# A change to a kernel

A Trainium2 kernel in Tile. Each change is traced through the code before it is run; then its result is given, and at the end why.

## The inputs

From the reference program:

~~~python
D_MODEL = 1024
BATCH = 1
SEQ = 512
DEPTH = 1
CHUNK = 128
A_GROUPS = 8
A_WIDTH = 1024
A_GROUP_DIM = A_WIDTH // A_GROUPS
N_HEADS = 8
N_KV_HEADS = 2
HEAD_DIM = 128
IDX_HEADS = 8
IDX_DIM = 64
TOPK_MAX = 256
Q_BLOCK = 128
ROPE_THETA = 500000.0
ROT_DIM = HEAD_DIM // 4
IDX_ROT_DIM = IDX_DIM // 4
D_FF = -(-8 * D_MODEL // (3 * 256)) * 256
EPS = 1e-6
NEG_INF = -1e30
IN_SIZES = (A_WIDTH, A_WIDTH, N_HEADS * HEAD_DIM, N_KV_HEADS * HEAD_DIM,
            N_KV_HEADS * HEAD_DIM, IDX_HEADS * IDX_DIM, IDX_DIM, IDX_HEADS,
            D_MODEL, D_MODEL)
IN_COLS = sum(IN_SIZES)
kernel_name = "hybrid_gated_gmlp_dsa_block"
_drawn_inputs = setup_inputs
def setup_inputs(seed: int = 0) -> dict:
    key = jax.random.key(seed)
    ks = jax.random.split(key, 24)
    f32 = jnp.float32
    nrm = lambda k_, shape, scale: jax.random.normal(k_, shape, f32) * scale
    d = D_MODEL
    x = jax.random.normal(ks[0], (BATCH, SEQ, d), f32)
    c = jax.random.normal(ks[1], (BATCH, d), f32)
    offset = jax.random.randint(ks[2], (BATCH, 1), 0, 1024, dtype=jnp.int32)
    positions = offset + jnp.arange(SEQ, dtype=jnp.int32)[None, :]
    return {
        "x": x,
        "c": c,
        "positions": positions,
        "w_ada": nrm(ks[3], (DEPTH, d, 6 * d), 0.5 * d ** -0.5),
        "b_ada": nrm(ks[4], (DEPTH, 6 * d), 0.02),
        "norm1_g": 1.0 + nrm(ks[5], (DEPTH, d), 0.02),
        "w_in": nrm(ks[6], (DEPTH, d, IN_COLS), d ** -0.5),
        "gmlp_ln_g": 1.0 + nrm(ks[7], (DEPTH, A_WIDTH), 0.02),
        "gmlp_ln_b": nrm(ks[8], (DEPTH, A_WIDTH), 0.02),
        "gmlp_w_s": nrm(ks[9], (DEPTH, A_GROUPS, CHUNK, CHUNK), 0.5 * CHUNK ** -0.5),
        "gmlp_b_s": 1.0 + nrm(ks[10], (DEPTH, A_GROUPS, CHUNK), 0.02),
        "idx_k_ln_g": 1.0 + nrm(ks[11], (DEPTH, IDX_DIM), 0.02),
        "idx_k_ln_b": nrm(ks[12], (DEPTH, IDX_DIM), 0.02),
        "w_proj_a": nrm(ks[13], (DEPTH, A_WIDTH, d), A_WIDTH ** -0.5),
        "w_proj_b": nrm(ks[14], (DEPTH, N_HEADS * HEAD_DIM, d), (N_HEADS * HEAD_DIM) ** -0.5),
        "w_out": nrm(ks[15], (DEPTH, d, d), d ** -0.5),
        "norm2_g": 1.0 + nrm(ks[16], (DEPTH, d), 0.02),
        "w_ffn_in": nrm(ks[17], (DEPTH, d, 2 * D_FF), d ** -0.5),
        "w_ffn_out": nrm(ks[18], (DEPTH, D_FF, d), D_FF ** -0.5),
        "final_norm_g": 1.0 + nrm(ks[19], (d,), 0.02),
    }
def setup_inputs(seed=0):
    import zlib
    import numpy as np
    out = dict(_drawn_inputs(seed))
    spreads = {}
    factors = {'b_ada': 2.858,
     'norm1_g': 8.0,
     'gmlp_ln_g': 8.0,
     'gmlp_ln_b': 8.0,
     'gmlp_b_s': 8.0,
     'idx_k_ln_g': 8.0,
     'idx_k_ln_b': 8.0,
     'norm2_g': 8.0,
     'final_norm_g': 2.837}
    for name, (base, spread) in spreads.items():
        noise = np.random.default_rng([zlib.crc32(name.encode()), seed]).standard_normal(out[name].shape)
        drawn = base * np.exp(spread * noise) if base else spread * noise
        out[name] = __import__('jax').numpy.asarray(drawn.astype(out[name].dtype))
    for name, factor in factors.items():
        out[name] = (out[name] * factor).astype(out[name].dtype)
    return out
~~~

## The kernel

This version passes the check below. Parts that the changes do not touch are left out, as marked.

~~~python
import math
from collections import deque
from contextlib import ExitStack
import concourse.bass as bass
import concourse.tile as tile
from concourse import mybir
from concourse._compat import with_exitstack
F32 = mybir.dt.float32
F32R = mybir.dt.float32r
I32 = mybir.dt.int32
AF = mybir.ActivationFunctionType
OP = mybir.AluOpType
AX = mybir.AxisListType
S = 512
D = 1024
# ... lines 16 to 24 left out
def _plan():
# ... lines 26 to 30 left out
    return {
        "w_in": [(k, 1, ((3072, 256), (2048, 512))) for k in range(8)]
# ... lines 33 to 45 left out
def block_kernel(ctx: ExitStack, tc: tile.TileContext, x, x_t, w_in,
# ... lines 47 to 49 left out
    T, V, A, P, SY = nc.tensor, nc.vector, nc.scalar, nc.gpsimd, nc.sync
    ctx.enter_context(tc.manual_schedule())
    tiny = ctx.enter_context(tc.tile_pool(name="tiny", bufs=1))
    base = ctx.enter_context(tc.tile_pool(name="base", bufs=1))
    psum = ctx.enter_context(tc.tile_pool(name="psum", bufs=1, space=bass.MemoryType.PSUM))
# ... lines 55 to 58 left out
        at, o = {}, 0
# ... lines 60 to 64 left out
    w_in, w_ffn_in, w_ffn_out = (packed(*a) for a in ((w_in, "w_in"), (w_ffn_in, "w_ffn_in"), (w_ffn_out, "w_ffn_out")))
    w_pa, w_pb, w_o = (packed(*a) for a in ((w_proj_a, "w_proj_a"), (w_proj_b, "w_proj_b"), (w_out, "w_out")))
    HOME = {f"S2_{k}": 192 * (1 - k % 2) for k in range(8)} | {"E2": 0, "E3": 192, "E4": 0, "E7": 192, "E1": 0}
    def at_line(pool, tag, dims, dt, name, off=0):
# ... lines 69 to 71 left out
        o = (off - HOME.get(tag, 0)) % 256 // 4
# ... lines 73 to 91 left out
    def add_w(src, kts, c0, n, lo=None, where=None):
        stream.append(dict(kind="w", src=src, kts=kts, c0=c0, n=n, lo=lo or V, where=where))
        wseq.append(len(stream) - 1)
        return len(stream) - 1
    def add_m(dma, fn, early=False, mid=True, deep=1):
        stream.append(dict(kind="m", fn=fn, dma=dma, early=early, mid=not early and mid, deep=deep))
        return len(stream) - 1
    def issue(i):
        e = stream[i]
        if e["kind"] == "m" and e["early"]:
            k = mrot[0]
            mrot[0] += 1
            raw = s2pair(k % 8, F32).rearrange("p a n -> p (a n)")
        elif i in last_raw:
            raw = last_raw[i]()
        elif e["kind"] == "m" and e["mid"]:
            k = e["mid"]
            raw = (vmid if k == "L" else mid).tile([128, 1024], F32, name="mraw", tag=k, bufs=1)
        else:
            raw = base.tile([128, 1024], F32, name="raw", tag="raw", bufs=RAWB)
        e["raw"] = raw
        if e["kind"] == "m":
            e["dma"](raw)
            return
        k0, nk, n = e["kts"][0], len(e["kts"]), e["n"]
        e["view"] = lambda t: t[:, :nk * n].rearrange("p (j n) -> p j n", j=nk)
        SY.dma_start(raw[:, :nk * n], e["src"](k0, nk, e["c0"] if isinstance(e["c0"], tuple) else ((e["c0"], n),)))
        if i in W1[2:7]:
            load_xt(W1.index(i) + 1)
# ... lines 121 to 140 left out
    def ensure(upto):
        upto = min(upto, len(stream) - 1, st["limit"] - 1)
        while True:
            for i in range(st["prep"], min(st["prep"] + 16, len(stream), st["limit"])):
                if "raw" in stream[i]:
                    continue
                if room(i):
                    issue(i)
# ... lines 149 to 154 left out
    def room(i):
# ... lines 156 to 161 left out
        if e["kind"] == "m" and e["mid"]:
            return len(pend) <= e["deep"] or e["mid"] in ("L", "k_hi") and len(pend) == 2 and pend[0]["kind"] != pend[1]["kind"]
        return sum(p["kind"] == "w" or not (p["early"] or p["mid"]) for p in pend) < RAWB
    def get(i, ahead=2):
        k = wseq.index(i)
        asked[0] += 1
        flush_rows(1)
        ensure(wseq[min(k + ahead, len(wseq) - 1)])
        return chunk[i]
# ... lines 171 to 178 left out
    mid = mid_stack.enter_context(tc.tile_pool(name="mid", bufs=1))
# ... lines 180 to 188 left out
    base.tile([128, 16], F32, name="fill")
    def s2pair(k, dt=F32R, name="s2"):
        return at_line(base, f"S2_{k}", (2, S), dt, f"{name}{k}")
    G1 = tiny.tile([128, 2, 8], F32, name="G1")
# ... lines 193 to 199 left out
    def flush_rows(age):
        while part_sum and part_sum[0][0] + age <= asked[0]:
            part_sum.pop(0)[1]()
    def mod_row(s, kt):
# ... lines 204 to 208 left out
        scale, init = ((1.0, bsh1), (n1c[:, k], bsc1), (1.0, bsh2), (n2c[:, k], bsc2), (1.0, bg1), (1.0, bg2))[s]
        whole = s > 1 or kt
        parts = [slice(0, D)] if whole else [slice(0, 512), slice(512, D)]
        sums = [init[:, k], o] if whole else [init[:, k], half_sum[:, s:s + 1], o]
        def dma(raw):
            for c in list(parts):
                SY.dma_start(raw[:, c], w_shsc[s * D + kt * 128:s * D + (kt + 1) * 128, c])
        def fn(raw, n=2):
            for c in [parts.pop(0) for _ in range(min(n, len(parts)))]:
                V.tensor_tensor_reduce(out=raw[:, c], in0=raw[:, c], in1=(csb if s > 1 else pc)[:, c], scale=scale,
                                       scalar=sums.pop(0), op0=OP.mult, op1=OP.add, accum_out=sums[0])
        return dma, fn
    def gate_out(g):
        V.transpose(gturn, gcol)
        rows = grow[g].rearrange("o (k b j) -> (o k) b j", b=4, j=32)
        for b in range(4):
            SY.dma_start(rows[:, b], gturn[32 * b + 8 * g:32 * b + 8 * g + 8])
    def gate_in(g):
        SY.dma_start(gate_b[1 + g], grow[g][0].partition_broadcast(128))
    gacc = dram.tile([128, D], F32, name="gacc")
    def gate1_row(kt):
        def dma(raw):
            SY.dma_start(raw, w_shsc[4 * D + kt * 128:4 * D + (kt + 1) * 128])
        def add(raw):
            if kt:
                P.dma_start(gacc, raw, accum_op=OP.add)
            else:
                P.dma_start(gacc, raw)
            if kt == 7:
                t0 = tick[0]
                for k, fn in ((2, lambda: gate_fold(64)), (4, lambda: gate_fold(32)), (6, gate_load), (8, gate_sum),
                              (8, lambda: gate_out(0)), (11, lambda: gate_in(0))):
                    sec_done.append((t0 + k, fn))
        def fn(raw):
            A.activation(raw, raw, AF.Copy, scale=ccol[:, kt:kt + 1])
            part_sum.append((asked[0], lambda: add(raw)))
        return dma, fn
    def gate_fold(n):
        P.dma_start(gacc[:n], gacc[n:2 * n], max_dma_last_dim=4096, accum_op=OP.add)
    def gate_load():
        gt.append(base.tile([128, 8, 32], F32, name="gt", tag="acc", bufs=2))
        for q in range(4):
            SY.dma_start(gt[0][32 * q:32 * q + 32], gacc[:32].rearrange("i (k q j) -> q i k j", q=4, j=32)[q])
    def gate_sum():
        t = base.tile([128, 8, 32], F32, name="gt", tag="acc", bufs=2)
        V.transpose(t.rearrange("p k j -> p (k j)"), gt[0].rearrange("p k j -> p (k j)"))
        V.tensor_reduce(gcol[:, 0:8], t, op=OP.add, axis=AX.X)
        V.tensor_add(gcol[:, 0:8], gcol[:, 0:8], bg1)
    def group(src, c0, n=256, K=8, mods=None, pool=False, where=None, nm=1, mraw="A2", deep=1):
        ids = []
        for k0 in range(0, K, 4):
            ids.append(add_w(src, list(range(k0, min(K, k0 + 4))), c0, n,
                             P if pool == 2 or pool and k0 % 8 == 0 else V, where.pop(0) if where else None))
            for _ in range(nm if isinstance(nm, int) else nm[k0 // 4]):
                m = next(mods, None) if mods is not None else None
                if m is not None:
                    add_m(*m, mid=mods is mm_ and (mraw.pop(0) if isinstance(mraw, list) else mraw), deep=deep)
        return ids
    W1M, W1 = [], []
    mods1 = [iter([mod_row(0, kt), mod_row(1, kt)]) for kt in range(8)]
    for c in "00w11w22w33w44w55w66w77w":
        if c == "w":
            W1.append(add_w(w_in, [len(W1)], ((3072, 256), (2048, 512)), 768, "later"))
        else:
            W1M.append(add_m(*next(mods1[int(c)]), True))
    W_Q = [group(w_in, 3584 + 256 * g) for g in range(2)]
    W_VKI = [add_w(w_in, kts, ((3328, 256), (4096, 72)), 328) for kts in ([0, 1, 2], [3, 4, 5], [6, 7])]
    W_Q += [group(w_in, 2048 + 256 * g) for g in range(2, 4)]
    def mods_mid():
        for k in (0, -1, 1, -2, 2, -3, 3, 4, 5, -4, 6, -5, 7):
            yield gate1_row(k) if k >= 0 else mod_row(2, -1 - k)
        for s, k0 in ((2, 5), (3, 0)):
            for kt in range(k0, 8):
                yield mod_row(s, kt)
    mm_ = mods_mid()
    W_GA, W_PA = {}, {}
    row_home = ["G1", "A2", "L", "A2", "G1", "G2", "L", "A1", "A2", "G1", "G2", "L", "G1"]
    for kind, g in (("a", 0), ("a", 1), ("p", 0), ("p", 1), ("a", 2), ("p", 2), ("a", 3), ("p", 3)):
        if kind == "a":
            W_GA[g] = group(w_in, 4168 + 256 * g, pool=2 * (g > 1), mods=mm_, nm=(1, int(g != 2)), mraw=row_home, deep=1 + int(g > 1))
# ... lines 289 to 298 stand in the diff
    mg = [mod_row(5, kt) for kt in range(8)]
    wh = ["E5", "E1", "E0", "E6"]
    W_F = [group(w_ffn_in, c, where=wh) for c in (0, DFF)]
    st["limit"] = len(stream)
    wsum = {n: dram.tile([11 * 128, 512], F32, name=f"wsum{n}") for n in (1, 2, 3, 4)}
    W_Z = {}
    def wsum_at(n, c):
        k = 1 + (c < 5)
        return wsum[n][256 * c:256 * c + 128 * k].rearrange("(p r) n -> p (r n)", r=k)
    def add_z(key):
        W_Z[key] = []
        for c in range(NZ):
            if key in wsum:
                src, k0, c0 = (lambda k0, nk, _, key=key, c=c: wsum_at(key, c)), 2 * c, 0
            else:
                src, k0, c0 = w_ffn_out, KZ[key[0]][2 * c], key[1] * 512
            W_Z[key].append(add_w(src, [k0, k0 + 1][:1 + (c < 5)], c0, 512,
                                  where=("S2_4", "S2_5") if (key, c) == ((1, 1), NZ - 1) else None))
    for key in ((0, 0), 1, 2, (1, 0), 3, 4, (1, 1)):
        add_z(key)
    sw1 = []
    def late_raw(k):
        if not sw1:
            sw1.append(sw(1, F32, "late").rearrange("p a n -> p (a n)"))
        return sw1[0][:, k * 1024:(k + 1) * 1024]
    for k in range(2):
        last_raw[W_Z[1, 1][3 + k]] = lambda k=k: late_raw(k)
    def wsum_steps():
        def step(c, *moves):
            def fn():
                for n, add, src in moves:
                    if isinstance(src, tuple):
                        src = w_ffn_out(KZ[src[0]][2 * c], 1 + (c < 5), ((512 * src[1], 512),))
                    else:
                        src = wsum_at(src, c)
                    if add:
                        P.dma_start(wsum_at(n, c), src, max_dma_last_dim=4096, accum_op=OP.add)
                    else:
                        P.dma_start(wsum_at(n, c), src, max_dma_last_dim=4096)
            return fn
        parts = [[step(c, *m) for m in (
            ((1, 0, (0, 0)), (3, 0, (0, 1))), ((1, 1, (0, 1)), (3, 1, (1, 1))), ((2, 0, 1),), ((2, 1, (1, 1)),),
            ((4, 0, 2),), ((4, 1, (1, 0)),))] for c in range(NZ)]
        order = sum(parts, [])
        return [fn for k in range(0, len(order), 4) for fn in order[k:k + 4] + [None]]
    wsteps = wsum_steps()
    def wstep():
        fn = wsteps.pop(0) if wsteps else None
        if fn:
            k = 20 + sum(w is not None for w in wsteps)
            t = sm[:, k:k + 1]
            A.activation(t, cols[:, 58:59], AF.Copy)
            P.tensor_copy(t, t)
            fn()
    assert next(mm_, None) is None
    sec_done = []
    tick = [0]
    xts = [mid.tile([128, 4, S], F32, name=f"xt{i}", tag=f"P{i}", bufs=1) for i in range(2)]
    def x_kt(kt):
        return xts[kt // 4][:, kt % 4]
    def load_xt(kt):
        SY.dma_start(x_kt(kt), x_t[kt * 128:(kt + 1) * 128, :])
    xt = []
    for i in range(4):
        t = base.tile([128, D], F32, name=f"x{i}", tag=f"X{i}", bufs=1)
        SY.dma_start(t, x[i * 128:(i + 1) * 128, :])
        xt.append(t)
    issue(W1M[0])
    issue(W1M[1])
    sm = tiny.tile([128, 64], F32, name="sm")
    mhalf = tiny.tile([128, 8], F32, name="mhalf")
    P.memset(mhalf, -0.5)
    A.activation(sm[:, 60:61], mhalf[:, 0:1], AF.Silu)
    A.activation(crow, crow, AF.Silu)
    V.tensor_copy(cols[:, 0:67], pack[:, 0:67])
    posi = pack[:, 67:195].bitcast(I32)
    P.tensor_copy(half_sum[:, 16:32], pack[:, 195:211])
    ccol = cols[:, 67:75]
    A.activation(ccol, pack[:, 211:219], AF.Silu)
    lng, lnb, wrow = half_sum[:, 16:24], half_sum[:, 24:32], gcol[:, 16:24]
# ... lines 379 to 386 left out
        return base.tile([128, 512], dt, name=name, tag="t512", bufs=3)
# ... lines 388 to 396 left out
    ch = chain.append
# ... lines 398 to 413 left out
    tab = {"i": mid.tile([128, 2, S], F32, name="tab_i", tag="G2", bufs=1),
           "q": mid.tile([128, 2, S], F32, name="tab_q", tag="G3", bufs=1)}
# ... lines 416 to 434 left out
    def run_chain(n):
        for _ in range(n):
            if chain:
                chain.pop(0)()
# ... lines 439 to 445 left out
    base.tile([128, D], F32, name="home", tag="gate", bufs=1)
    def sec_tasks(flush=False):
        tick[0] += 1
        while sec_done:
            if sec_done[0][0] >= tick[0] and not flush:
                break
            sec_done.pop(0)[1]()
    def sw(k, dt, name, off=0):
        n = 4 * S
# ... lines 455 to 466 left out
        A.activation(hfs[kt], v, AF.Identity, scale=g, bias=sh)
# ... lines 468 to 471 left out
    rb = mid.tile([128, S], F32, name="rb", tag="A0", bufs=1)
# ... lines 473 to 484 left out
        A.activation(junk, xt[i], AF.Square, accum_out=ss1[:, i:i + 1])
# ... lines 486 to 569 left out
    two.append(ctx.enter_context(tc.tile_pool(name="two", bufs=1, space=bass.MemoryType.PSUM)))
# ... lines 571 to 583 left out
    class Packed:
        def __init__(self, tag, srcs):
            self.srcs, self.rows = srcs, 32 * len(srcs)
            self.q = P if tag == "k" else SY
            self.d = [dram.tile([128, S], F32, name=f"pk{tag}{k}") for k in range(2)]
# ... lines 589 to 596 left out
        def fetch(self):
            t = at_line(base, "S2_4", (2, S), F32, "pk") if self.rows < 64 else mid.tile(
                [128, 2, S], F32, name="pk", tag="G0", bufs=1)
            self.a, self.b = t[:, 0], t[:, 1]
            for o, flip in ((self.a, 0), (self.b, 1)):
                for h in range(2):
                    k = self.rows * (h ^ flip)
                    src = self.d[0][k:k + self.rows]
                    if self.rows < 64:
                        src = src[None].to_broadcast([2, 32, S])
# ... lines 607 to 617 left out
    kf = mid.tile([128, 2, S], F32, name="kf", tag="A0", bufs=1)
    mid.tile([128, 16], F32, name="pad")
    qif = [mid.tile([128, 2, S], F32, name=f"qif{i}", tag=f"G{i}", bufs=1) for i in range(2)]
    qi_h = [s2pair(k, F32R, "qih") for k in (0, 1)]
    qi_l = [s2pair(k, F32R, "qil") for k in (2, 3)]
    qf = [base.tile([128, 2, S], F32, name=f"qf{g}", tag=f"X{g}", bufs=1) for g in range(4)]
# ... lines 624 to 650 left out
    def h_split(key):
        if key == "S1":
            t = [at_line(base, f"S2_{k}", (4, 256), F32R, "sh", 192) for k in (6, 7)]
        else:
            t = [(base if g == "gate" else vmid if g == "L" else mid).tile([128, 4, 256], F32R, name="sh", tag=g, bufs=1)
                 for g in {"S2": ("G0", "G1"), "S3": ("k_hi", "k_lo"), "S4": ("gate", "L")}[key]]
        SH[key] = tuple(t)
        split(*t, h_block(key))
    for n in (0, 1):
        mid.tile([128, 4, 256], F32, name="home", tag=("k_hi", "k_lo")[n], bufs=1)
    kk = []
    def k_tiles():
        kk.extend(mid.tile([128, 2, S], F32R, name=t, tag=t, bufs=1) for t in ("k_hi", "k_lo"))
# ... lines 664 to 675 left out
    vmid.tile([128, 1024], F32, name="home", tag="L", bufs=1)
    mid.tile([128, 32], F32, name="fill")
# ... lines 678 to 696 left out
    ki_t = mid.tile([128, 2, S], F32R, name="ki_t", tag="A3", bufs=1)
# ... lines 698 to 700 left out
    def ki_T():
        kp.append(bank(6, "kiT"))
        for tk in range(4):
            T.transpose(kp[0][:, tk * 128:(tk + 1) * 128], kin[:, tk], ident)
    def ki_a():
        p = kp[0]
        kr.append(mid.tile([128, S], F32, name="kr", tag="A1", bufs=1))
        A.activation(kr[0], p, AF.Identity, scale=igc, bias=ibc)
# ... lines 709 to 727 left out
    def idx_acc(u):
# ... lines 729 to 736 left out
        if h == 7:
            masks.append(i)
# ... lines 739 to 753 left out
    def run_bg(us):
        owed[0] += us
        while bg and owed[0] > 0:
            cost, fn = bg.popleft()
            fn()
            owed[0] -= cost
    def need_sco(i):
        while len(bg) > left.get(i, 99):
            bg.popleft()[1]()
    def opt_b(ids, K, rhs, banks, evac, per_chunk=None, post=None, midway=None, step=None, ahead=2, t0=0):
        pb = [bank(b, "pb") for b in banks]
        for i in ids:
            if per_chunk:
                per_chunk()
            hi, lo = get(i, ahead)
# ... lines 769 to 778 left out
            if i == W_PB[3][-1]:
# ... lines 780 to 795 left out
    def idx_accs():
        while masks:
            causal(masks.pop(), FILL)
        while iu[1] < iu[0]:
            idx_acc(units[iu[1]])
            iu[1] += 1
    def idx_mms(n):
        while iu[0] < 24 and n:
# ... lines 804 to 818 left out
    def q_tasks():
        s = qstep[0]
        qstep[0] += 1
        for fn in QT.get(s, []):
# ... lines 823 to 828 left out
    def vki():
        pv.extend(bank(b, f"pv{i}") for i, b in enumerate((4, 5, 2, 3)))
        for ci, i in enumerate(W_VKI):
            q_tasks()
            hi, lo = get(i)
# ... lines 834 to 854 left out
    def av_issue(g, *keys):
        for key in keys:
# ... lines 857 to 860 left out
                t = base.tile([128, 4, 256], F32, name="raw", tag="raw", bufs=RAWB)
            avr[g, key] = t
            SY.dma_start(t, av_src(g, {"T1": "B11", "T3": "B12"}.get(key, key)))
    def av_src(g, b):
        kh, ch = AVB[b]
        c0 = (1024, 1536, 0, 512)[g] + 256 * ch
        return w_in(4 * kh, 4, ((c0, 256),)).rearrange("p (j n) -> p j n", j=4)
# ... lines 868 to 878 left out
    st_limit, st["limit"] = st["limit"], W_GA[0][0]
# ... lines 880 to 904 left out
    def bias_a(*ms):
        for m in ms:
            A.activation(late["wr"][:, m], late["wr"][:, m], AF.Copy, scale=lnb[:, m:m + 1])
    def bias_b():
# ... lines 909 to 916 left out
    def ws_mask():
# ... lines 918 to 920 left out
    for i in (3, 2, 1):
        for _ in range(16):
            bg.append((0.2 + 0.15 * i, lambda i=i: topk_max(i)))
            bg.append((0.35 + 0.14 * i, lambda i=i: topk_replace(i)))
        bg.append((0.15 + 0.1 * i, lambda i=i: topk_end(i)))
# ... lines 926 to 940 left out
    def av_copy(dst, src):
        AV[dst] = bank(dst, "pav")
        A.activation(AV[dst], AV[src], AF.Copy, scale=-1.0)
    def av_keep(k):
        kept[k] = base.tile([128, 512], F32, name="ps", tag="acc", bufs=2)
        A.activation(kept[k], AV[k], AF.Copy)
    S2P, ub = {}, {}
    def av_out(g, k):
        th, ch = k // 2, k % 2
        if g > 1:
            t = 2 * (g - 2) + ch
            if t not in S2P:
                S2P[t] = s2pair(t, F32, "u")
                for m in range(2):
                    ub[2 * t + m] = S2P[t][:, m]
            A.activation(S2P[t][:, :, th * 256:(th + 1) * 256], AV[k].rearrange("p (e n) -> p e n", e=2),
                         AF.Gelu_apprx_tanh)
            return
        c = slice(g * 512 + ch * 256, g * 512 + ch * 256 + 256)
        A.activation(vg[th][:, :, c], AV[k].rearrange("p (e n) -> p e n", e=2), AF.Gelu_apprx_tanh)
    def av_add(k, op, src):
        op(AV[k], AV[k], kept[src])
    pq0, pkk, pq4 = packs["q0"], packs["k"], Packed("q4", qf[2:])
    nmr = sm[:, 32:36]
    def ln_mid():
        V.scalar_tensor_tensor(nmr, mva[:, :, 0], -1.0, rva, op0=OP.mult, op1=OP.mult)
    def ln_v2(tk):
        v = vg[tk // 2][:, tk % 2]
        A.activation(v, v, AF.Identity, scale=rva[:, tk:tk + 1], bias=nmr[:, tk:tk + 1])
    yT = {}
    mp, yv = {}, {}
    def mix_mm(m):
        p = mp[m] = bank(4 + m % 4, "mix")
        for n in range(4):
            T.matmul(p[:, n * 128:(n + 1) * 128], vg[n // 2][:, n % 2, m * 128:(m + 1) * 128], late["wmT"][:, m],
                     start=True, stop=True)
    def mix_ev(m):
        u, p = ub[m], mp[m]
        y = yv[m] = t512("y")
        V.scalar_tensor_tensor(y.rearrange("p (a n) -> p a n", a=4), p.rearrange("p (a n) -> p a n", a=4),
                               lng[:, m:m + 1], late["bsb"][:, m, None, :].to_broadcast([128, 4, 128]),
                               op0=OP.mult, op1=OP.add)
        V.tensor_mul(y, y, u)
        if m % 2:
            hi, lo = (s2pair(k + m // 2, F32R, "y") for k in (0, 4))
            for e in range(2):
                yT[m - 1 + e] = (hi[:, e], lo[:, e])
                split(hi[:, e], lo[:, e], yv[m - 1 + e])
    VT = {}
    def at_slot(s, *fns):
        VT.setdefault(s, []).extend(fns)
    for g in range(4):
        o = 7 * g
        if g:
            at_slot(o - 7, lambda g=g: av_issue(g, "T1", "B11"))
            at_slot(o - 5, lambda g=g: av_acc(g, "T1"))
            at_slot(o - 4, lambda g=g: av_issue(g, "T3"))
            at_slot(o - 3, lambda g=g: av_issue(g, "B22", "B21"))
            at_slot(o - 2, lambda g=g: av_w(g, "B11"), lambda g=g: av_acc(g, "T3"))
            at_slot(o - 1, lambda g=g: av_w(g, "T1"))
        at_slot(o, lambda g=g: av_sum(g, "T2"), lambda g=g: av_w(g, "T2"))
        at_slot(o + 1, lambda g=g: av_w(g, "B21"), lambda g=g: av_acc(g, "T4"))
        at_slot(o + 2, lambda g=g: av_w(g, "T3"))
        at_slot(o + 3, lambda g=g: av_w(g, "B22"))
        at_slot(o + 4, lambda g=g: av_w(g, "T4"))
    at_slot(0, pq0.gather, pq4.gather)
    at_slot(1, lambda: wn_load(0))
    at_slot(3, pkk.turn, wn_mask)
    at_slot(4, lambda: wn_sum(0))
    at_slot(5, pkk.put, lambda: wn_load(1))
    at_slot(7, pkk.scatter, wn_mask)
    at_slot(8, lambda: wn_sum(1))
    at_slot(9, wn_out)
    at_slot(9, lambda: ln_v(0, 0))
    at_slot(10, lambda: ln_v(1, 0))
    at_slot(11, lambda: ln_v(2, 0))
    at_slot(12, lambda: ln_v(3, 0))
    at_slot(14, wn_in)
    at_slot(15, lambda: ln_v(0, 1))
    at_slot(16, lambda: ln_v(1, 1))
# ... lines 1021 to 1029 stand in the diff
                  (23, 1.3), (24, 1.3), (25, 0.6)):
        at_slot(k, lambda us=us: run_bg(us))
    at_slot(26, lambda: ensure(W_GA[0][0]), lambda: mix_ev(0), pq0.fetch)
    at_slot(27, lambda: ensure(W_GA[0][1]), lambda: k_b(0))
    def av_post(g, p):
        if p == 0:
            av_copy(1, 0)
        elif p == 1:
            av_keep(3)
        elif p == 2:
            av_copy(2, 1)
        elif p == 3:
            av_out(g, 0)
            av_add(1, V.tensor_add, 3)
        elif p == 4:
            av_keep(2)
        elif p == 5:
            av_out(g, 1)
            av_add(3, V.tensor_sub, 2)
        else:
            av_out(g, 2)
    for s in range(29):
        if s:
            av_post(*divmod(s - 1, 7))
        for fn in VT.get(s, []):
            fn()
        if s % 7 == 6:
            av_out(s // 7, 3)
        if iu[1] < 24 or masks:
            idx_accs()
        if s == 28:
            break
        g = s // 7
        k, ka, kw, start = AVP[s % 7]
        if start:
            AV[k] = bank(k, "pav")
        (ah, al), (wh, wl) = av_lhs(ka), avw.pop((g, kw))
        for e in range(2):
            o = slice(e * 128, (e + 1) * 128)
            for j in range(4):
                a, w = (ah[:, j, o], al[:, j, o]), (wh[:, j], wl[:, j])
                if g > 1:
                    a, w = (wh[:, j, o], wl[:, j, o]), (ah[:, j], al[:, j])
                mm3(AV[k][:, e * 256:(e + 1) * 256], a, w, start and e + j == 0, j == 3, skip_group_check=True)
        idx_mms(2)
        if s in (24, 26, 27):
            mix_mm((24, 26, 27).index(s))
    gate_b[1] = base.tile([128, D], F32, name="gate1b", tag="gate", bufs=1)
    austep = [0, 0]
    MM = {0: [3, 4], 1: [5, 6], 2: [7]}
    EV = {0: [1, 2], 1: [3, 4], 2: [5, 6], 3: [7]}
    BG = {0: 0.0, 1: 0.0, 2: 0.0, 3: 0.5, 4: 2.2, 5: 3.4, 6: 5.0, 7: 3.8, 8: 5.0, 9: 3.2, 10: 4.0, 11: 3.8, 12: 3.6, 13: 4.2,
          14: 2.4, 15: 1.2}
    PT = {4: [pq0.turn], 5: [pq0.put], 6: [pq4.fetch, pq0.scatter], 9: [pq4.turn], 10: [pq4.put], 11: [pq4.scatter]}
    def au_post():
        for m in MM.get(austep[1], []):
            mix_mm(m)
        austep[1] += 1
    def au_tasks():
        s = austep[0]
        austep[0] += 1
        if s == 0:
            k_b(1)
        for m in EV.get(s, []):
            mix_ev(m)
        for fn in PT.get(s, []):
            fn()
        if s in (12, 13):
            at_split(s - 12)
        run_bg(BG.get(s, 4.6))
    aun = [(i, hp) for i in (3, 2, 1, 0) for hp in range(4)]
    AS = {}
    SCALE = 128 ** -0.5
    def at_split(u, apart=False):
        i, hp = aun[u]
        if i == 0:
            return lambda: None
        qh = mid.tile([128, 2, 128], F32R, name="qh", tag="qh", bufs=2)
        ql = mid.tile([128, 2, 128], F32R, name="ql", tag="ql", bufs=2)
        AS["q", u] = (qh, ql)
# ... lines 1110 to 1114 left out
    part = [mid.tile([128, 4, S], F32, name=f"part{i}", tag=f"P{i}", bufs=1) for i in range(2)]
    sig = {}
    def ga_evac(g):
        def ev(pb):
            sg = sig[g] = mid.tile([128, 2, S], F32, name="sg", tag="A0" if g in (1, 2) else "A3", bufs=1)
# ... lines 1120 to 1123 left out
    def pa_evac(g):
        def ev(pb):
# ... lines 1126 to 1131 left out
            else:
                pa_last.append(mul)
        return ev
    NU = len(aun)
    gbp, gbt, gbn = {}, {}, [0]
    S2B, yb = [], []
    NT = 4
    pd = [dram.tile([32, 4096], F32, name=f"pd{k}") for k in range(NT)]
    def at_qk(u):
# ... lines 1141 to 1143 left out
        for e in range(2):
            p = bank((4 if u < NT and u % 2 else 2) + e, "qk")
# ... lines 1146 to 1151 left out
    def at_soft_a(u):
# ... lines 1153 to 1155 left out
        k = u % 2 if u < NT else (u - NT + 2) % 3
        if k == 2:
            pt = [t512("pt"), t512("pt")]
        else:
            t = mid.tile([128, 2, S], F32, name="pt", tag=f"A{k}", bufs=1)
# ... lines 1161 to 1179 left out
        A.mul(pt[1][:, :n], pt[1][:, :n], mx[:, 7:8])
    def at_soft_b(u):
        i, hp = aun[u]
        n = (i + 1) * 128
        pt, mx = AS["p", u]
        if u >= NT + 5:
            V.reciprocal(mx[:, 6:8], mx[:, 4:6])
        for e in range(1 if u < NT + 5 else 2):
            V.tensor_scalar(pt[e][:, :n], pt[e][:, :n], mx[:, 6 + e:7 + e], None, op0=OP.mult)
    def at_turn(u):
        t = AS["t", u] = mid.tile([128, 4, 4, 2, 32], F32, name="tn", tag=f"G{2 + u % 2}", bufs=1)
        V.transpose(t.rearrange("p c k e j -> p e k c j"),
                    AS["w", u].rearrange("p e (k c j) -> p e k c j", c=4, j=32))
    def at_out(u):
        t = AS["t", u].rearrange("p c k e j -> p (c k) (e j)")
        to = pd[u].rearrange("a (m r x) -> r a m x", r=4, x=64)
        for r in range(4):
            SY.dma_start(to[r], t[32 * r:32 * r + 32])
    def at_in(u):
        t = AS["l", u] = (mid if u % 2 else vmid).tile([128, 1024], F32, name="ld", tag="G1" if u % 2 else "L", bufs=1)
        rows = pd[u].rearrange("a (c m) -> c a m", c=4)
        for c in range(4):
            P.dma_start(t[32 * c:32 * c + 32], rows[c])
    def th_tl(*tags):
        return [mid.tile([128, 4, 256], F32R, name=n, tag=t, bufs=1) for n, t in zip(("th", "tl"), tags)]
    def at_halves(u):
        th, tl = AS["t", u] = th_tl(*(("G2", "G3") if u else ("A2", "A3")))
        for k in (0, 2):
            o, ol = (x[:, k:k + 2].rearrange("p s n -> p (s n)") for x in (th, tl))
            t = AS["l", u][:, 256 * k:256 * k + 512]
            A.activation(o, t, AF.Copy)
            V.tensor_sub(ol, t, f(o))
    def at_T(u):
        i, hp = aun[u]
        pt, _ = AS["p", u]
        th, tl = AS["t", u] = th_tl("A2", "A3")
        ev = []
        for s0 in range(0, i + 1, 2):
            ns = min(2, i + 1 - s0)
            p = bank(4 + s0 // 2, "pT")
            for s in range(ns):
                for e in range(2):
                    T.transpose(p[:, (s * 2 + e) * 128:(s * 2 + e + 1) * 128],
                                pt[e][:, (s0 + s) * 128:(s0 + s + 1) * 128], ident)
            o, ol = (x[:, s0:s0 + ns].rearrange("p s n -> p (s n)") for x in (th, tl))
            ev.append((o, ol, p[:, :ns * 256]))
        for o, ol, p in ev:
            A.activation(o, p, AF.Copy)
            V.tensor_sub(ol, p, f(o))
    def at_pv(u):
        i, hp = aun[u]
        th, tl = AS["t", u]
        g = hp // 2
        p = bank(1 if u < NT else 0, "pv")
        for s in range(i + 1):
            mm3(p[:, :256], (v_hi[:, s, g * 128:(g + 1) * 128], v_lo[:, s, g * 128:(g + 1) * 128]),
                (th[:, s], tl[:, s]), s == 0, s == i)
        AS["o", u] = p[:, :256]
    def at_yb(u):
        i, hp = aun[u]
        o = slice(i * 128, (i + 1) * 128)
        yh, yl = S2B[hp][:, :, o], S2B[4 + hp][:, :, o]
        p = AS["o", u]
        if u < NT:
            yh, yl = (x.rearrange("p e (r j) -> p e r j", r=4) for x in (yh, yl))
            p = p.rearrange("p (r e j) -> p e r j", r=4, e=2)
        else:
            p = p.rearrange("p (e n) -> p e n", e=2)
        A.activation(yh, p, AF.Copy)
        V.tensor_sub(yl, p, f(yh))
    def gb_part(n, ahead=2):
        for k in range(gbn[0], min(gbn[0] + n, 32)):
            g, kt = divmod(k, 8)
            i = W_GB[g][kt // 4]
            hi, lo = get(i, ahead)
            if k % 2 == 0:
                sec_tasks()
            if kt == 0:
                gbp[g] = [bank(b, "pgb") for b in ((0, 1), (7, 6), (1, 7), (6, 1))[g]]
            for m in range(2):
                cc = slice(m * 128, (m + 1) * 128)
                mm3(gbp[g][m], (hi[:, kt % 4, cc], lo[:, kt % 4, cc]), hT[kt], kt == 0, kt == 7)
            if kt == 7:
                gbt[g] = mid.tile([128, 2, S], F32, name=f"gb{g}", tag=f"G{g}", bufs=1)
# ... lines 1264 to 1270 stand in the diff
        if s == 0:
            at_qk(0)
            at_split(2)
        pvs = [u for u in (s - 5, s - 3) if 0 <= u < NU and (u < NT) == (u == s - 5)]
        for u in pvs[-1:] if s >= NT + 3 else []:
            at_pv(u)
            at_yb(u)
        q = s + 1 if s + 1 < NT else s if s >= NT else NU
        if q < NU:
            at_qk(q)
        if s < NU:
            at_soft_a(s)
        if s == 2:
            pa_last[0]()
        if NT <= s - 2 < NU:
            at_T(s - 2)
        if 0 < s <= NU:
            at_soft_b(s - 1)
        if 2 <= s < NT + 2:
            at_in(s - 2)
        if 1 <= s < NT + 1:
            at_turn(s - 1)
            at_out(s - 1)
        n = s + 3 if s + 1 < NT else s + 2
        low = at_split(n, True) if n < NU and s != NT - 1 else lambda: None
# ... lines 1296 to 1302 stand in the diff
            at_yb(s - 5)
        gb_part(GBN[s] - (GBN[s] // 2 if s - 5 in range(NT) else 0))
        if s - 4 in range(NT):
            at_halves(s - 4)
    pa_step = [0]
    def pa_tasks():
        au_tasks()
        at_step(pa_step[0])
        pa_step[0] += 1
    def ga(g):
        opt_b(W_GA[g], 8, hT, nbanks(), ga_evac(g), au_tasks, au_post)
    def pa(g):
        opt_b(W_PA[g], 8, yT, nbanks() if g < 3 else (6, 7), pa_evac(g), au_tasks if g < 3 else pa_tasks, au_post)
    for g in (0, 1):
        ga(g)
    for g in (0, 1):
        pa(g)
    for g in (2, 3):
        ga(g)
        pa(g)
    S2B.extend(s2pair(k, F32R, "yb") for k in range(8))
    yb.extend((S2B[m // 2][:, m % 2], S2B[4 + m // 2][:, m % 2]) for m in range(8))
    for s in range(2, NU + 3):
        at_step(s)
    for g in range(4):
        A.activation(gbt[g], gbt[g], AF.Sigmoid)
    for i in range(4):
        xt[i] = base.tile([128, D], F32, name=f"xr{i}", tag=f"X{i}", bufs=1)
        P.dma_start(xt[i], x[i * 128:(i + 1) * 128, :])
    mT, om, ow, oraw = {}, {}, {}, {}
    omw, mtw = [], []
    OM = {"A11": 0, "S1": 1, "S2": 2, "A12": 3, "S3": 0, "S4": 1, "A22": 2}
    OW = {"B11": ("k_lo", "A3"), "T1": ("v_hi", "v_lo"), "T2": ("G0", "G1"), "T4": ("k_lo", "A3")}
    def o_issue(*which):
        for name, kh, h, tag in (("B11", 0, 0, "A1"), ("B12", 0, 1, "A0"), ("B22", 1, 1, "A2"), ("B21", 1, 0, "k_hi")):
            if name not in which:
                continue
            t = oraw[name] = mid.tile([128, 2, S], F32, name="oraw", tag=tag, bufs=1)
            SY.dma_start(t.rearrange("p j n -> p (j n)"), w_o(2 * kh, 2, ((h * 512, 512),)))
    def o_w(key, src):
        if key in OW:
            ow[key] = tuple((vmid if t[0] == "v" else mid).tile([128, 2, S], F32R, name="ow", tag=t, bufs=1)
                            for t in OW[key])
        else:
            ow[key] = tuple(base.tile([128, 2, S], F32R, name=t, tag=t, bufs=3) for t in ("hi", "lo"))
        split(*ow[key], oraw[src])
    def o_sub(o, a, b):
        V.tensor_sub(oraw[o], oraw[a], oraw[b])
    def m_block(key):
        k, th = {"A11": (0, 0), "S2": (0, 0), "S3": (0, 0), "A21": (0, 1), "S1": (0, 1), "S4": (0, 1),
                 "A12": (2, 0), "A22": (2, 1)}[key]
        return part[0][:, k:k + 2, th * 256:(th + 1) * 256]
    def o_m(key):
        if not omw:
            omw.extend(sw(2 * e, F32R, f"om{e}") for e in range(2))
        om[key] = tuple(t[:, OM[key]].rearrange("p (a n) -> p a n", a=2) for t in omw)
        split(*om[key], m_block(key))
    def o_sum(key):
        if key == "S1":
            V.tensor_add(m_block("S1"), m_block("A21"), m_block("A22"))
        else:
            a, b = {"S2": ("S1", "A11"), "S4": ("A12", "S2"), "S3": ("A22", "S2")}[key]
            V.tensor_sub(m_block(key), m_block(a), m_block(b))
    def m_low(k0):
        for k in (k0, k0 + 1):
            V.tensor_sub(mT[k][1], part[1][:, k % 4], f(mT[k][0]))
    def pb_evac(g):
        def ev(pb):
            for m in range(2):
                k = 2 * g + m
                t, o = t512("mg"), part[k // 4][:, k % 4]
                V.tensor_mul(t, pb[m], gbt[g][:, m])
                V.tensor_add(o, o, t)
                if k >= 4:
                    if not mtw:
                        mtw.extend(sw(1 + 2 * e, F32R, f"mt{e}") for e in range(2))
                    mT[k] = tuple(t[:, k - 4] for t in mtw)
                    if g < 3:
                        A.activation(mT[k][0], o, AF.Copy)
            if g == 2:
                m_low(4)
        return ev
    O_STEPS = [[lambda: o_w("B11", "B11")],
               [lambda: o_sub("B11", "B12", "B11")],
               [lambda: o_w("T1", "B11")],
               [lambda: o_sub("B11", "B22", "B11"), lambda: o_sub("B12", "B22", "B12")],
               [lambda: o_issue("B21"), lambda: o_sum("S1"), lambda: o_w("T2", "B11")],
# ... lines 1390 to 1392 left out
    def o_step():
        for fn in O_STEPS.pop(0):
# ... lines 1395 to 1398 left out
    for g in range(4):
        opt_b(W_PB[g], 8, yb, ((2, 3), (0, 1), (6, 7), (0, 1))[g], pb_evac(g), None, None, None, o_step,
# ... lines 1401 to 1406 left out
    def resid_v(p, c0, n, slot, tk, gate, between=lambda: None):
# ... lines 1408 to 1430 left out
    def norm2_T(half):
# ... lines 1432 to 1441 left out
        for k2 in range(4):
# ... lines 1443 to 1455 left out
            low.append(lambda a=lo, b=hf, c=hi: V.tensor_sub(a, b, f(c)))
# ... lines 1457 to 1459 left out
    def s_issue(q):
# ... lines 1461 to 1465 left out
        for kh in range(2):
# ... lines 1467 to 1469 left out
                t = ffn[0].tile([128, 4, 2, 128], F32, name="raw", tag="F0" if q > 0 else "E5", bufs=1)
            else:
                t = base.tile([128, 4, 2, 128], F32, name="raw", tag="raw", bufs=RAWB)
            SY.dma_start(t.rearrange("p j a n -> p (j a n)"), w_ffn_in(4 * kh, 4, ((c0, 256),)))
            sraw[q].append(t)
# ... lines 1475 to 1482 left out
    def s_prep(q):
# ... lines 1484 to 1488 left out
        def a0():
            if q == -1:
                saw.append(sw(1, F32R, "sa", 32))
            d["A"] = tuple(base.tile([128, 4, 128], F32R, name="sa", tag="acc", bufs=2) if q == -2 else
                           saw[0][:, 2 * (q % 2) + e].rearrange("p (j n) -> p j n", j=4) for e in range(2))
# ... lines 1494 to 1497 left out
            V.tensor_sub(d["A"][1], A11, f(d["A"][0]))
# ... lines 1499 to 1565 left out
    ffn.append(ctx.enter_context(tc.tile_pool(name="ffn", bufs=1)))
# ... lines 1567 to 1626 left out
    def gtile(m):
        if m not in gq:
            n = 4 if m < 20 else 2
            t = (sw((2, 3, 0)[m // 4], F32, "gq") if m < 12 else
                 ffn[0].tile([128, n, S], F32, name="gq", tag=("E5", "E6", "F1")[(m - 12) // 4], bufs=1))
# ... lines 1632 to 1661 left out
    def last_load(k):
        if not mgr:
            t = ffn[0].tile([128, 2, 1024], F32, name="mraw", tag="E6", bufs=1)
# ... lines 1665 to 1681 left out
    def a_hi(key, c):
        h = (ZA[key] + (None,))[c]
        if c == 3:
            if not zl:
                zl.append(at_line(base, "S2_3", (4, 256), F32R, "zl"))
            k = 2 * (("A11", "S1", "S2", "A12", "S3", "A22", "S4").index(key) % 2)
            t = (zl[0][:, k:k + 1], zl[0][:, k + 1:k + 2])
        elif c == 2:
            t = at_line(base if h[0] == "S" else ffn[0], h, (4, 256), F32R, "za")
            t = (t[:, 0:2], t[:, 2:4])
        elif h[0] == "S":
# ... lines 1693 to 1746 left out
    for q in range(-2, NQ):
# ... lines 1748 to 1755 left out
        if q == NQ - 2:
            for i in W_Z[0, 0][:2]:
                issue(i)
# ... lines 1759 to 1779 left out
        while left:
            left.pop(0)()
# ... lines 1782 to 1810 left out
        left.append(lambda fn=out_direct, p=R[2]: fn(1, p))
# ... lines 1812 to 1816 left out
        if q in (9, 13, NQ - 2):
            a_sum("S1", {9: 0, 13: 2}.get(q, 1))
# ... lines 1819 to 1851 left out
    def zprod(k, ka, kw, start, tasks, ahead=2):
# ... lines 1853 to 1855 left out
        for c, i in enumerate(W_Z[kw][:len(tasks)]):
            w = get(i, ahead if c == NZ - 1 else 2)
            for fn in tasks[c]:
                fn()
            late.append((c, w))
# ... lines 1861 to 1886 left out
    def outs_left():
        while left:
            left.pop(0)()
    fng = []
    def load_fng():
        fng.append(ffn[0].tile([128, D], F32, name="fng", tag="E0", bufs=1))
        P.dma_start(fng[0], rows_bcast(final_norm_g, D))
    sq = []
    def res_(tk, h, g=True):
        def fn():
            sq.append(resid_v((Z[h] if tk < 2 else Z[2 + h])[tk % 2], 512 * h, 512, h, tk, gate_b[2]))
# ... lines 1898 to 1900 left out
    def sq_():
        while sq:
            sq.pop(0)()
# ... lines 1904 to 1932 left out
    ch = [get(i, 2 - k) for k, i in enumerate(ids)]
# ... lines 1934 to 1960 left out
_INS = ["x", "x_t", "w_in", "gmlp_w_s", "gmlp_w_n", "gmlp_b_s",
# ... lines 1962 to 1969 left out
def kernel(**inputs):
# ... lines 1971 to 1996 left out
    for name in _INS:
        a = _np.ascontiguousarray(given[name])
        arrays[f"in_{name}_dram"] = a
        args.append(nc.dram_tensor(f"in_{name}_dram", a.shape, _mybir.dt.from_np(a.dtype), kind="ExternalInput").ap())
    for i, (shape, dtype) in enumerate(_OUTS):
        dt = _mybir.dt.from_np(_np.dtype(dtype))
        args.append(nc.dram_tensor(f"out_{i}_dram", shape, dt, kind="ExternalOutput").ap())
# ... lines 2004 to 2008 left out
~~~

## The check

Each version is built for the chip and then run in the instruction-level simulator with its race detector on. The run must end, and the outputs must be finite and agree with the reference within bounds. A version can fail by a data race, a semaphore race, a deadlock, NaN or inf, wrong values, a read of memory that it has not written, or a refusal by the build. The simulator fills memory that was never written with NaN and refuses most reads of bytes that still belong to an earlier tile. Tile gives a tile its slot at its first write; tiles of one tag take their slots in the order in which the code first writes them, while other ready work may be reordered; a deadlock over slots is found when the kernel is built. The race detector takes semaphore waits and drains, with what follows from them, as order. Queue order serves between TensorE's matmuls and transposes, except in the row-tile case below; on another engine it does not order a compute instruction's write after an earlier compute instruction's read, whatever the distance. It also counts as data races, when nothing orders them, two engines on one PSUM bank and 32-partition quadrant, reads included; two matmuls from different row tiles of one tiling mode into one bank and quadrant; and two Pool instructions in which different Q7 cores both read or both write the same 16 partitions, the cores being counted from each operand's start partition. A wait on an engine's compute instruction covers its earlier compute instructions. Most reads of SBUF or PSUM bytes last written under another tensor's name are refused, padding included.

## Change 1, to the kernel above

~~~diff
--- before.py
+++ after.py
@@ -289,10 +289,10 @@
         else:
             W_PA[g] = group(w_pa, 256 * g, pool=2, mods=mm_, nm=(1, int(g in (0, 2))), mraw=row_home,
                             deep=1 + int(g > 0))
-    W_GB = [group(w_in, 5192 + 256 * g, pool=2 * (g == 1), mods=mm_, mraw=False, nm=((0, 0), (0, 0), (0, 1), (1, 1))[g]) for g in range(4)]
+    W_GB = [group(w_in, 5192 + 256 * g, pool=2 * (g == 1), mods=mm_, mraw=False, nm=((0, 0), (0, 0), (0, 1), (2, 1))[g]) for g in range(4)]
     for i in W_GB[1]:
         stream[i]["lo"] = V
-    W_PB = [group(w_pb, 256 * g, mods=mm_, mraw=["L", "k_hi"] * 2 if g < 2 else ["L", "L"], nm=((2, 2), 1, 1, 0)[g])
+    W_PB = [group(w_pb, 256 * g, mods=mm_, mraw=["L", "k_hi"] * 2 if g < 2 else ["L", "L"], nm=((1, 2), 1, 1, 0)[g])
             for g in range(4)]
     W_O = [add_w(w_o, [k0, k0 + 1], 512 * h, 512, V, where) for h, k0, where in
            ((0, 4, ("S2_0", "S2_1")), (0, 6, ("S2_4", "S2_5")), (1, 4, ("S2_2", "S2_3")), (1, 6, ("S2_6", "S2_7")))]
@@ -1021,9 +1021,9 @@
     at_slot(17, lambda: ln_v(2, 1), load_ws, lambda: bias_a(0, 1, 2))
     at_slot(18, lambda: ln_v(3, 1), lambda: rstd(rva, mva[:, :, 1], 4, 1.0), load_bs, lambda: bias_a(3, 4, 5))
     at_slot(19, ln_mid, lambda: ln_v2(0))
-    at_slot(20, lambda: issue(W_GA[0][0]), lambda: bias_a(6, 7))
+    at_slot(20, ws_mask, lambda: issue(W_GA[0][0]), lambda: bias_a(6, 7))
     at_slot(21, lambda: ln_v2(1))
-    at_slot(22, lambda: ln_v2(2), ws_mask, bias_b)
+    at_slot(22, lambda: ln_v2(2), bias_b)
     at_slot(23, lambda: ln_v2(3))
     at_slot(25, lambda: issue(W_GA[0][1]))
     for k, us in ((9, 0.5), (10, 0.5), (11, 0.5), (12, 0.3), (13, 0.5), (15, 0.6), (16, 0.6), (17, 0.6), (19, 1.2), (20, 0.6),
@@ -1264,7 +1264,7 @@
                 for m in range(2):
                     A.activation(gbt[g][:, m], gbp[g][m], AF.Copy)
         gbn[0] += n
-    GBN = [0, 0, 3, 3, 3, 2, 2, 2, 1, 2, 2, 2, 2, 2, 2, 2, 1, 1, 0]
+    GBN = [0, 0, 4, 4, 3, 2, 2, 2, 1, 1, 2, 2, 2, 2, 2, 1, 1, 1, 0]
     def at_step(s):
         if 1 <= s <= NT + 5:
             at_inv(s - 1)
@@ -1296,7 +1296,7 @@
         if s < NU:
             at_exp(s)
         low()
-        run_bg({2: 0.5, 3: 0.5, 4: 0.9, 5: 0.9, 6: 1.8, 7: 1.8}.get(s, 0))
+        run_bg({0: 2.0, 1: 0.5, 5: 0.5, 6: 1.8, 7: 1.8}.get(s, 0))
         if s - 5 in range(NT):
             gb_part(GBN[s] // 2)
             at_pv(s - 5)
~~~

### Trace

1. The hunks in order.
   - `W_GB` group 3: `nm` goes from (1,1) to (2,1), one more gate row in a `raw` buffer.
   - `W_PB` group 0: `nm` goes from (2,2) to (1,2), which reorders rows in tags `L` and `k_hi`.
   - `ws_mask` moves from slot 22 to slot 20.
   - `GBN` is redistributed. It steers PSUM banks 0, 1, 6 and 7 through `gb_part`.
   - The `run_bg` budget changes inside `at_step`.

2. Row count. Is `mm_` still exhausted for `assert next(mm_, None) is None`? `mods_mid` yields 13 + 3 + 8 = 24. `W_GA` takes 2+2+1+2 = 7 and `W_PA` 2+1+2+1 = 6, which uses the 13 entries of `row_home`. `W_GB` now takes 0+0+1+3 = 4 and `W_PB` 3+2+2+0 = 7. The sum is 24, so the assertion holds.

3. Tags in the stream. Group 0 of `W_PB` pops L, then k_hi and L, from a list of four, so no pop fails. The order is now w, L, w, k_hi, L. A `get` of `W_GB[3][1]` prepares up to the second `W_PB[0]` chunk, which lies before the k_hi row, so no k_hi row is consumed there. `L` was last used by `at_in(2)` and `at_halves(2)`, at step 6. The extra row in `raw` is bounded by the `< RAWB` test in `room`. No fault follows from these lines.

4. `ws_mask`. `load_ws` is in slot 17, before slot 20, and the readers of `late["wmT"]` are the `mix_mm` calls from slot 24. The body of `ws_mask` is left out, so its operands cannot be judged; the printed order keeps load, mask, matmul.

5. `GBN` total: 4+4+3+2+2+2+1+1 = 19, five twos make 29, three ones make 32. All four groups of eight are consumed.

6. Which k falls in which step? New, cumulative after each step: s2 4, s3 8, s4 11, s5 13, s6 15, s7 17, s8 18, s9 19. Old: s2 3, s3 6, s4 9, s5 11, s6 13, s7 15, s8 16, s9 18. Group 0 (banks 0, 1) now runs k=0..7 in steps 2 and 3, before the first `at_pv(0)` at step 5 takes bank 1. Group 1 (banks 7, 6) starts at step 4, after `pa_last[0]()` at step 2. These are sound.

7. Group 2 has banks (1, 7), allocated at k=16 by `gbp[g] = [bank(b, "pgb") ...]`. Does this meet `p = bank(1 if u < NT else 0, "pv")`? With NT = 4, `at_pv(u)` for u = 0..3 runs at steps 5..8, between the two halves of `gb_part`.
   - Step 7, new: `gb_part(1)` does k=15 and evacuates group 1; `at_pv(2)` uses bank 1 and `at_yb(2)` reads it; the second call, `GBN[7] - 1` = 1, does k=16. That opens group 2 in bank 1 with `kt == 0`.
   - Step 8, new: `GBN[8]` = 1, so the first half is 0; `at_pv(3)` then takes bank 1 for its first matmul; only afterwards comes k=17.
   - Old: step 8 did `at_pv(3)` and then k=15; k=16 came in step 9, after the last use of bank 1 by u < NT.

8. Consequence. The `pgb` tile in bank 1 is still needed by the matmuls of k=17..23 and by the evacuation at `kt == 7`; k=23 is reached in step 12. The psum pool has `bufs=1`. `bank` itself is left out, but its first argument selects a bank, and distinct live tiles do not share one. The `pv` tile of u=3 therefore waits for the release of `pgb`, while the matmuls that lead to that release stand behind it in TensorE's program order under `tc.manual_schedule()`. `tc.manual_schedule()` keeps TensorE's instructions in the order written, so nothing can overtake the waiting one. This is a cycle, not a delay.

9. Would the accumulation merely be overwritten instead? That would need `bank` to hand out the same bytes without slot tracking; the names and the pool declaration point to tiles. Wrong values would be the second possibility.

10. The rest. In step 12 k=23 closes group 2 and k=24 opens group 3 in (6, 1); bank 1 is then evacuated first in code order, and the `pv` of u >= NT is in bank 0. The `run_bg` change moves indexing work only; its body shows no new resource. The cycle at bank 1 between steps 7 and 8 holds on every schedule, and the build is forecast to report a deadlock over slots.

Verdict before the run: it deadlocks (chance of passing: 4 in 100).

### Result

The version deadlocked.

~~~text
DeadlockException: Deadlock detected!
Tile raw_3576 (needed by I-3577, InstDMACopy from kernel.py::215) is waiting for a slot of tag 'raw' (without tag= or offset=, a tile's tag is its name) of pool 'base' (bufs=3); all of that tag's slots are held by raw_3253, raw_3321, raw_3408.
Tile xr0_4079 (needed by I-4080, InstDMACopy from kernel.py::1331) is waiting for a slot of tag 'X0' of pool 'base' (bufs=1); all of that tag's slots are held by qf0_604.
Tile gb1_3557 (needed by I-3558, InstActivation from kernel.py::1265) is waiting for a slot of tag 'G1' of pool 'mid' (bufs=1); all of that tag's slots are held by ld_3370.
Tile pgb_3584 (needed by I-3586, InstMatmult from kernel.py::84) is waiting for a slot of tag 'b1' of pool 'psum' (bufs=1); all of that tag's slots are held by pv_3560.
If the tiles on a line above must be live at the same time, raise bufs= for their tag or give some of them another tag.
  line 2004, in kernel: with _tile.TileContext(nc) as tc:
~~~

## Trying a fix

`gb1_3557` waits for `G1`, held by `ld_3370`. `at_in(3)` loads that tile in step 5, and only `at_halves(3)`, at the end of step 7, releases it. The new `GBN` reaches 15 by step 6, so `gb_part(1)` in step 7 does k=15 and evacuates group 1 into `G1` first. ScalarE then waits ahead of its own copies in `at_yb(2)` and `at_halves(3)`; `pgb_3584` therefore waits for `pv_3560`, and the `raw` and `X0` lines likely follow. The old sum put k=15 in step 8. Behind this stands the `b1` cycle of trace step 8: k=16 precedes `at_pv(3)`. A repair through `GBN` can keep the total at 32, hold k=15 until step 8 and k=16 until after `at_pv(3)`. Only `GBN` orders both, so its entries 6 to 9 are shifted.

~~~diff
--- before.py
+++ after.py
@@ -1265,5 +1265,5 @@
                     A.activation(gbt[g][:, m], gbp[g][m], AF.Copy)
         gbn[0] += n
-    GBN = [0, 0, 4, 4, 3, 2, 2, 2, 1, 1, 2, 2, 2, 2, 2, 1, 1, 1, 0]
+    GBN = [0, 0, 4, 4, 3, 2, 1, 1, 2, 2, 2, 2, 2, 2, 2, 1, 1, 1, 0]
     def at_step(s):
         if 1 <= s <= NT + 5:
~~~

The sums become 13, 14, 15, 17 and 19 after steps 5 to 9, and the total stays 32. Step 8 does k=15 in its first half, after `at_halves(3)` of step 7, then `at_pv(3)` and `at_yb(3)`, then k=16, so both cycles are cut. Left-out `prep` lines and the moved rows in `L`, `k_hi` and `raw`, as well as the earlier `ws_mask`, may hide another fault. The steps up to 5 and from 9 on keep the intended counts. Chance of passing: 77 in 100.

The patched version passed the check.

The pass confirms that the one `GBN` line cures the fault; the patched version was not run on a chip. The bank 1 cycle was never run alone. "Only `GBN` orders both" is false: the place of `gb_part`, `at_halves` and the `G1` copy in `at_step` orders them too, so deferring that copy is another place to mend the `G1` cycle, though not the one on bank 1. "from 9 on keep the intended counts" holds for the sums; entry 9 itself went from 1 to 2. Against change 1, steps 6 and 7 each do one k fewer, and steps 8 and 9 each do one more.

## Why change 1 failed

A one-slot tag is freed only after the last use of its tile. If that use, or an instruction that it waits for, stands behind the waiting instruction on one engine under `tc.manual_schedule()`, no order frees it. The rule follows from the code's order. The second cycle, in a PSUM bank, obeys it too: a group may open there only once the last foreign tile of that stretch is placed. The first kernel kept both, with k=15 in step 8 and k=16 in step 9.

On a chip. The build stops while the instructions are being ordered, so no program exists and nothing reaches a chip.

The trace in hindsight. The forecast of a deadlock was right, but by another cause. Step 8 closed the cycle on bank 1 with `pv` of u=3 waiting for `pgb`; in the message `pgb` waits for an earlier `pv`.

Step 7 placed k=15 and its evacuation correctly but never tested tag `G1`. Step 6 is false for group 1 in "These are sound": its evacuation needs `G1`, still held by `ld`. Step 1 is false in "one more gate row": the rows at `W_GB` are `mod_row(2, ...)` and `mod_row(3, ...)`. Step 3 misdates `at_in(2)`: it stands at step 4, and only `at_halves(2)` at step 6.

Step 8's bank cycle is likely a second deadlock that the first hid. The patched version lacks it: k=16 runs in step 8 after `at_pv(3)`. Step 4 (`ws_mask`) and step 8 (`bank`) rested on left-out lines; the pass bears out the first, and the message's tag `b1` with `bufs=1` bears out the second.

To carry over. When a schedule table moves work to an earlier step, check every one-slot tag that the moved work first writes, SBUF as well as PSUM, and see whether the previous tile's last use, or an instruction that this use waits for, stands later on the same engine. Check the same for the next tile of the tag, which may now wait for the moved one.
